# A change to a kernel

A Trainium2 kernel in raw Bass. Each change is traced through the code before it is run; then its result is given, and at the end why.

## The inputs

From the reference program:

~~~python
D_MODEL = 1024
BATCH = 1
SEQ = 512
DEPTH = 1
DEC_BATCH = 8
DEC_SEQ = 8
PAST_LEN = 256
PAGE_SIZE = 128
D_RNN = D_MODEL
LRU_BLOCKS = 16
LRU_BLOCK = D_RNN // LRU_BLOCKS
LRU_CONV = 4
LRU_C = 8.0
ATT_PATTERNS = ((128, 1), (512, 4), (2048, 16))
N_GROUPS = len(ATT_PATTERNS)
HEADS_PER_GROUP = 4
HEAD_DIM = 128
ATT_W = N_GROUPS * HEADS_PER_GROUP * HEAD_DIM
ATT_OUT = HEADS_PER_GROUP * HEAD_DIM
ATT_Q_BLOCK = 128
D_FF = 3 * D_MODEL
FFN_CONV = 3
N_IN = 2 * D_RNN + 3 * ATT_W + 2 * D_MODEL
IN_SPLITS = (D_RNN, 2 * D_RNN, 2 * D_RNN + ATT_W, 2 * D_RNN + 2 * ATT_W,
             2 * D_RNN + 3 * ATT_W, 2 * D_RNN + 3 * ATT_W + D_MODEL)
NORM_EPS = 1e-6
NEG_BIG = -1e30
kernel_name = 'hawk_dilated_swa_convffn_step'
~~~

The reference program's inputs, by name, type and shape:

~~~text
x_prompt: float32 [1, 512, 1024]
x_sample: float32 [8, 8, 1024]
state_lru_h: float32 [1, 8, 1024]
state_lru_conv: float32 [1, 8, 3, 1024]
cache_k_g0: float32 [1, 8, 128, 4, 128]
cache_v_g0: float32 [1, 8, 128, 4, 128]
cache_k_g1: float32 [1, 8, 256, 4, 128]
cache_v_g1: float32 [1, 8, 256, 4, 128]
cache_k_g2: float32 [1, 8, 256, 4, 128]
cache_v_g2: float32 [1, 8, 256, 4, 128]
state_ffn_conv: float32 [1, 8, 2, 6144]
norm1_g: float32 [1, 1024]
w_in: float32 [1, 1024, 8704]
conv_a_w: float32 [1, 4, 1024]
conv_a_b: float32 [1, 1024]
lru_wa: float32 [1, 16, 64, 64]
lru_ba: float32 [1, 1024]
lru_wx: float32 [1, 16, 64, 64]
lru_bx: float32 [1, 1024]
lru_lambda: float32 [1, 1024]
q_norm_g: float32 [1, 3, 128]
k_norm_g: float32 [1, 3, 128]
w_br_a: float32 [1, 1024, 1024]
w_br_b: float32 [1, 512, 1024]
w_out: float32 [1, 1024, 1024]
norm2_g: float32 [1, 1024]
w_up: float32 [1, 1024, 6144]
conv_f_w: float32 [1, 3, 6144]
conv_f_b: float32 [1, 6144]
w_down: float32 [1, 3072, 1024]
~~~

## The kernel

This version passes the check below. Parts that the changes do not touch are left out, as marked.

~~~python
from contextlib import ExitStack
import concourse.bass as bass
from concourse import mybir
F32 = mybir.dt.float32
F32R = mybir.dt.float32r
ALU = mybir.AluOpType
ACT = mybir.ActivationFunctionType
AX_X = mybir.AxisListType.X
P = 128
D = 1024
KT = D // P
SEQ = 512
NB, NT = 8, 8
NS = NB * NT
TOK = SEQ + NS
HALF = TOK // 2
PAST = 256
NG, NH, HD = 3, 4, 128
GW = NG * HD
AW = NG * NH * HD
# ... lines 21 to 23 left out
XA0, GA0, Q0, K0, V0, GTA0, GTB0 = 0, D, 2 * D, 2 * D + AW, 2 * D + 2 * AW, 2 * D + 3 * AW, 3 * D + 3 * AW
# ... lines 25 to 32 left out
STRIP, SLOTS = 32, 2
DIA = SLOTS * P + NT * SLOTS
CLS = (0, P, HALF, HALF + P)
V_CW, V_CB, V_BA, V_BX, V_LAM, V_N1, V_N2, V_SC, V_H0 = 0, 4, 5, 6, 7, 8, 9, 10, 34
V_N = 42
F_W, F_B, F_S, F_N = 0, 3, 4, 20
FPK, SPK = 6, 4
XPAD, XSEQ = 3, 3 + NT
XS0 = XPAD + SEQ
XW = XS0 + NB * XSEQ
LW = XW - XPAD
UPAD, USEQ = 2, 2 + NT
US0 = UPAD + SEQ
UW = US0 + NB * USEQ
CW = UW - UPAD
NRAW, NSPL = 3, 6
NTL = 5
NSLOT = 3 * NTL
U_GA = 9 * NH
U_LRU = U_GA + KT
U_BB = U_LRU + 3 * KT
U_BA = U_BB + KT
U_OUT = U_BA + KT
U_FFN = U_OUT + KT
U_ALL = U_FFN + 2 * FT + 3 * KT
NPAIR, NRND = FT, 3
PPR = NPAIR // NRND
def ring(u):
    return u % NSPL if u < U_GA else (u - U_GA) % 2
def parts(u):
    return u + 1 + 3 + (u >= U_BA)
def rows_tiles(t):
    return (t + 1) - (t + 1) // NTL
def up_unit(i):
    return U_FFN + 2 * i + KT * min((i - 1) // PPR if i else 0, NRND - 1)
def down_unit(r, m):
    pairs = min((r + 1) * PPR + 1, NPAIR)
    return U_FFN + 2 * pairs + KT * r + m
def ffn_steps():
    for i in range(NPAIR):
        yield "up", i, 0
        for r in range(NRND):
            if i == min((r + 1) * PPR, NPAIR - 1):
# ... lines 76 to 83 stand in the diff
    w_br_a = t["w_br_a"][0].rearrange("(k p) n -> p k n", p=P)
    w_br_b = t["w_br_b"][0].rearrange("(k p) n -> p k n", p=P)
    w_out = t["w_out"][0].rearrange("(k p) n -> p k n", p=P)
    w_up = t["w_up"][0].rearrange("(k p) n -> p k n", p=P)
    w_down = t["w_down"][0].rearrange("(k p) n -> p k n", p=P)
    out = t["out"]
    def cols(w, c, k0=0, kn=KT):
        return w[:, k0:k0 + kn, c:c + P]
    units = []
    for hp in range(NH):
        for base in (K0, Q0, V0):
            for g in range(NG):
                units.append(cols(w_in, base + (g * NH + hp) * HD))
    for m in range(KT):
        units.append(cols(w_in, GTA0 + m * P))
    for c in range(KT):
        units += [cols(w_in, XA0 + c * P), cols(w_in, GA0 + c * P), cols(w_in, GTB0 + c * P)]
    for m in range(KT):
        units.append(cols(w_br_b, m * P, 0, NH))
    for m in range(KT):
        units.append(cols(w_br_a, m * P))
    for m in range(KT):
        units.append(cols(w_out, m * P))
    for kind, i, m in ffn_steps():
        if kind == "up":
            assert up_unit(i) == len(units)
            units += [cols(w_up, i * P), cols(w_up, DFF + i * P)]
        else:
            assert down_unit(i, m) == len(units)
            units.append(cols(w_down, m * P, i * PPR, PPR))
    assert len(units) == U_ALL
    nkt = [u.shape[1] for u in units]
    x_rows = t["x_prompt"][0].rearrange("(i r) d -> r i d", r=NCLS)
    x_srows = t["x_sample"].rearrange("b t d -> (b t) d")
    ctx = ExitStack()
    with ctx:
        def sem(name):
            return ctx.enter_context(nc.semaphore(name))
        def at(start, name, shape, dt=F32):
            return nc.alloc_sbuf_tensor_at(name, shape, dt, offset=start)
        KB = 1024
        o_const = 16512
        o_vt = o_const + 1056
# ... lines 127 to 198 left out
        sg_a = at(o_r, "sg_a", [P, KT, TOK])
# ... lines 200 to 243 left out
        ps = [ctx.enter_context(nc.psum_tensor(f"ps{i}", [P, 1024], F32)) for i in range(4)]
        pu = [ps[1], ps[0]]
        acc = [p[:, :].rearrange("p (h n) -> p h n", h=2)[:, :, 0:HALF] for p in pu]
        TQ, SC, TRN = ps[1], ps[2], ps[3]
# ... lines 248 to 264 left out
        sc_ps, sc_read, mx_ready, p_ready, pT_ps, pT_ready = (sem(x) for x in ("sc_ps", "sc_read", "mx_ready", "p_ready", "pT_ps", "pT_ready"))
        o_ps, r_ready, o_ready, at_ps, at_ready = (sem(x) for x in ("o_ps", "r_ready", "o_ready", "at_ps", "at_ready"))
# ... lines 267 to 269 left out
        kcT_ps, kcT_used = sem("kcT_ps"), sem("kcT_used")
        kcT_rdy = [sem("kcT_rdy0"), sem("kcT_rdy1")]
        gw_zero, gw_in = sem("gw_zero"), sem("gw_in")
        l_link, xa_pad, xc_rdy, gate_ps, l_gr, gate_read = (sem(x) for x in ("l_link", "xa_pad", "xc_rdy", "gate_ps", "l_gr", "gate_read"))
        as_rdy, aa_rdy, a2_rdy, m2_rdy, mul_rdy, y_rdy, y_hi_rdy, y_lo_rdy = (sem(x) for x in ("as_rdy", "aa_rdy", "a2_rdy", "m2_rdy", "mul_rdy", "y_rdy", "y_hi_rdy", "y_lo_rdy"))
        lst_rdy, lst_ps, lrow_rdy, l_out = sem("lst_rdy"), sem("lst_ps"), sem("lrow_rdy"), sem("l_out")
        sga_rdy, mg_rdy, mg_hi_rdy, mg_lo_rdy = (sem(x) for x in ("sga_rdy", "mg_rdy", "mg_hi_rdy", "mg_lo_rdy"))
        x2_in, x2_ps, x2_cp, sq2_rdy, sq_added, sq2_hi_rdy, sq2_lo_rdy, sq2_used, x2_pad = (sem(x) for x in (
            "x2_in", "x2_ps", "x2_cp", "sq2_rdy", "sq_added", "sq2_hi_rdy", "sq2_lo_rdy", "sq2_used", "x2_pad"))
        ones_rdy = sem("ones_rdy")
        root2_rdy, rinv2_rdy, xg2_hi, xg2_lo = (sem(x) for x in ("root2_rdy", "rinv2_rdy", "xg2_hi", "xg2_lo"))
        u_pad, f_link, cg_rdy, gl_rdy, cv_rdy, gm_rdy, g_hi_rdy, g_lo_rdy = (sem(x) for x in ("u_pad", "f_link", "cg_rdy", "gl_rdy", "cv_rdy", "gm_rdy", "g_hi_rdy", "g_lo_rdy"))
        fst_rdy, fst_ps, frow_rdy, f_out = sem("fst_rdy"), sem("fst_ps"), sem("frow_rdy"), sem("f_out")
        yt_ps, yt_rdy, y_out = sem("yt_ps"), sem("yt_rdy"), sem("y_out")
        def diag(row):
            slots = row.rearrange("p (s n) -> p s n", n=P + NT)[:, :, 0:P]
            return slots.rearrange("p s (j n) -> p s j n", n=STRIP)[:, :, :, 0:NT]
        def strip(row, s, j):
            return row[:, s * P + j * STRIP:s * P + (j + 1) * STRIP]
        def strips(ap):
            used = ap.rearrange("p (j n) -> p j n", n=STRIP)[:, :, 0:SLOTS * NT]
            return used.rearrange("p j (s t) -> p s j t", t=NT)
        def by_batch(ap):
            return ap.rearrange("p (s j t) -> p s j t", s=SLOTS, t=NT)
        def halves(b):
            return b.rearrange("p (h n) -> p h n", h=2)
        def prompt(b):
            return halves(b)[:, :, 0:2 * P].rearrange("p h (r i) -> p h r i", r=2)
        def sample(b):
            return halves(b)[:, :, 2 * P:HALF].rearrange("p h (b t) -> p h b t", t=NT)
        def acc_prompt(a):
            return a[:, :, 0:2 * P].rearrange("p h (r i) -> p h r i", r=2)
        def acc_sample(a):
            return a[:, :, 2 * P:HALF].rearrange("p h (b t) -> p h b t", t=NT)
        def in_classes(b):
            return b.rearrange("p (i h r) -> p h r i", h=2, r=2)
        def group(b, w):
            return b.rearrange("p (g d) -> p g d", d=w)
        def gbank(tl):
            return ps[0][:, 512 * (tl % 2):512 * (tl % 2) + GW]
        def feature_bank(g):
            return TQ[:, 0:SEQ] if g == 0 else SC[:, 512 * (g - 1):512 * g]
        def sample_features(g):
            return TQ[:, SEQ + g * P:SEQ + g * P + NS]
        def o_bank():
            return TRN[:, 6 * P:7 * P]
        def oT_bank():
            return TRN[:, 7 * P:8 * P]
        def window(j):
            return STRIP * max(j - 1, 0)
        def key_bank(b):
            return TRN[:, 512 * (b % 2):512 * (b % 2) + 512]
        def seqs(ap, width):
            return ap.rearrange("p (b n) -> p b n", n=width)
        def done(eng, u):
            if u < U_GA:
                eng.wait_ge(tile_done, NTL * (u // 3 + 1))
            else:
                eng.wait_ge(unit_done, u - U_GA + 1)
        def freed(u):
            return (u - U_GA) // 2
        def taken(eng, u):
            eng.wait_ge(acc_free[u % 2], freed(u) + 1)
        block = ctx.enter_context(nc.Block())
        @block.sync
        def _(sp):
            def load(u):
                if u >= NRAW:
                    sp.wait_ge(lo_ready, parts(u - NRAW))
                if u == U_BA:
                    for k, s in ((slice(0, 4), raw_in[u % NRAW]), (slice(4, KT), raw_late)):
                        sp.dma_start(w_raw[:, u % NRAW, k, :], units[u][:, k, :]).then_inc(s, 16)
                    return
                sp.dma_start(w_raw[:, u % NRAW, 0:nkt[u], :], units[u]).then_inc(raw_in[u % NRAW], 16)
            def load_half(u, q):
                k = slice(4 * q, 4 * q + 4)
                sp.dma_start(w_raw[:, u, k, :], units[u][:, k, :]).then_inc((raw_in, raw_half)[q][u], 16)
            sp.dma_start(x_tok[:, 0, :], x_rows[0]).then_inc(x_in[0], 16)
            sp.dma_start(const[:, :], t["consts"][:, 0:C_PM]).then_inc(s_const, 16)
            for u in range(3):
                load_half(u, 0)
            sp.dma_start(x_tok[:, 1, :], x_rows[1]).then_inc(x_in[1], 16)
            for u in range(3):
                load_half(u, 1)
            for r in range(2, NCLS):
                sp.dma_start(x_tok[:, r, :], x_rows[r]).then_inc(x_in[r], 16)
            sp.dma_start(x_tok[0:NS, NCLS, :], x_srows).then_inc(x_in[NCLS], 16)
            for u in range(3, 6):
                load(u)
            sp.dma_start(masks[:, :], t["consts"][:, C_PM:C_N]).then_inc(s_mask, 16)
            for u in range(6, U_ALL):
                load(u)
            def store_y(m, n0, n1):
                sp.dma_start(out[0][0].rearrange("(n p) d -> p n d", p=P)[:, n0:n1, m * P:(m + 1) * P],
                             y_tok[:, n0:n1, m * P:(m + 1) * P]).then_inc(y_out, 16)
# ... lines 365 to 375 left out
        def _(pool):
# ... lines 377 to 412 left out
            def store(hp, kv, g):
                buf = v_tok if kv else k_tok
                o_p, o_s = out[4 + 2 * g + kv][0, 0], out[13 + 2 * g + kv]
                s = kv_out[2 * g + kv]
# ... lines 417 to 451 left out
            pool.wait_ge(at_ready, 5 * NH)
# ... lines 453 to 490 left out
        def _(pe):
# ... lines 492 to 533 left out
                    for i, (part, x) in enumerate(((0, x_hi), (0, x_lo), (1, x_hi))):
                        for a in range(2):
                            last = mm(pu[u % 2][:, 512 * a:512 * a + HALF], w[:, part, k, :],
                                      x[:, k, HALF * a:HALF * (a + 1)],
                                      start=(k == 0 and i == 0), stop=(k == n - 1 and i == 2))
                last.then_inc(unit_done, 1)
            def x_to_features(r):
                if r >= 2:
                    pe.wait_ge(h_lo_rdy, r)
                bank = TRN if r % 2 else TQ
                rows = NS if r == NCLS else P
                for c in range(KT):
                    if c == 0 or (r == 0 and c == KT // 2):
                        pe.wait_ge(x_norm, r + 2 if r else 1 + 2 * c // KT)
                    last = tr(bank[:, c * rows:(c + 1) * rows], x_tok[0:rows, r, c * P:(c + 1) * P], ident[0:rows, 0:rows])
                    if r == 0 and c == KT // 2 - 1:
                        last.then_inc(xT_ps, 1)
                last.then_inc(xT_ps, 1)
            def warm(n):
                for _ in range(n):
                    mm(TRN[:, 512:512 + GW], sq[:, 0:P], sq[:, :], start=True, stop=True)
            def vector_rows():
                pe.wait_ge(s_nat, 16 * 10)
                for c in range(KT):
                    last = tr(TRN[:, c * V_N:(c + 1) * V_N], nat_v[:, c * P:(c + 1) * P], ident[0:V_N, 0:V_N])
                last.then_inc(vt_ps, 1)
            def ffn_vector_rows(i):
                if i == 0:
                    pe.wait_ge(s_nat_f, 48)
                    pe.wait_ge(vt_ready, 1)
                n = FPK * F_N
                for g in range(4):
                    last = tr(TRN[:, 512 * i + g * n:512 * i + (g + 1) * n], nat_f[:, 4 * i + g, :], ident[0:n, 0:n])
                if i == 1:
                    last.then_inc(vt_ps, 1)
            def to_features(hp, kv, g):
                n = 6 * hp + NG * kv + g
                pe.wait_ge(scaled, n + 1)
                if g == 0:
                    if n:
                        pe.wait_ge(tq_rdy, n)
                        pe.wait_ge(tqs_rdy, 2 * hp + kv)
                    else:
                        pe.wait_ge(s_zero, 1)
                    if hp and not kv:
                        pe.wait_ge(sc_read, 5 * hp)
                buf = q_tok if kv else k_tok
                for r in range(NCLS):
                    tr(feature_bank(g)[:, r * P:(r + 1) * P], buf[:, r, g, :], ident)
                tr(TQ[:, SEQ + g * P:SEQ + (g + 1) * P], buf[:, NCLS, g, :], ident).then_inc(tq_ps, 1)
            def cached_keys_T(hp, b):
                n = hp * NB + b
                pe.wait_ge(kc_in[n // 2 % 2], 80 * (n // NKC + 1))
                if b == 0:
                    pe.wait_ge(vt_ready, 2)
                    if hp:
                        pe.wait_ge(at_ready, 5 * hp)
                if n >= 2:
                    pe.wait_ge(kcT_rdy[n % 2], n // 2)
                for i in range(4):
                    last = tr(key_bank(b)[:, i * P:(i + 1) * P], kc[:, n % NKC, i, :], ident)
                last.then_inc(kcT_ps, 1)
            def cached_scores(hp, s):
                n = hp * NB + 4 * s + 3
                for p in range(2):
                    pe.wait_ge(kcT_rdy[p], (n + 1) // 2)
                if s == 0:
                    pe.wait_ge(tq_rdy, 6 * hp + 6)
                    pe.wait_ge(tqs_rdy, 2 * hp + 2)
                for g, c0, cn in ((0, 0, P), (1, P, 2 * P), (2, 3 * P, P)):
                    for j in range(4):
                        last = mm(SC[j * STRIP:(j + 1) * STRIP, c0:c0 + cn], strip(dia[:, g, :], s, j), kcT[:, j, c0:c0 + cn],
                                  start=(s == 0 and g == 0), stop=(s == SLOTS - 1), skip_group_check=True)
                last.then_inc(kcT_used, 4)
                if s == SLOTS - 1:
                    for g in range(NG):
                        last = mm(SC[:, 512 + g * NS:512 + (g + 1) * NS], qb[:, g, :], kT[:, g, SEQ:TOK], start=True, stop=True)
                    last.then_inc(sc_ps, 1)
            def scores(hp, i):
                e, r = hp * 5 + i, i - 1
                pe.wait_ge(sc_read, e)
                if i == 1:
                    pe.wait_ge(tq_rdy, 6 * hp + 6)
                rows = slice(r * P, (r + 1) * P)
                keys = kT[:, 0, 0:SEQ].rearrange("p (c i) -> p c i", c=NCLS)
                for j in range(4):
                    mm(SC[j * STRIP:(j + 1) * STRIP, 0:2 * P].rearrange("p (c i) -> p c i", c=NCLS),
                       qT[:, 0, r * P + j * STRIP:r * P + (j + 1) * STRIP], keys[:, :, window(j):window(j) + NWK],
                       start=True, stop=True)
                mm(SC[:, 2 * P:3 * P], qT[:, 1, rows], kT[:, 1, rows], start=True, stop=True)
                mm(SC[:, 3 * P:4 * P], qT[:, 2, rows], kT[:, 2, rows], start=True, stop=True).then_inc(sc_ps, 1)
            def probs_T(hp, i):
                e = hp * 5 + i
# ... lines 627 to 635 stand in the diff
                    for g in range(NG):
                        last = tr(TRN[0:NS, 512 + g * P:512 + (g + 1) * P], prob[:, 512 + g * NS:512 + (g + 1) * NS], ident)
                last.then_inc(pT_ps, 1)
            def values(hp, i):
# ... lines 640 to 646 stand in the diff
                    srcs = [(probT[:, (1 + g) * P:(2 + g) * P], v_tok[:, r, g, :]) for g in (1, 2)]
                else:
                    pe.wait_ge(g_free, rows_tiles(NSLOT * hp + 13))
                    pe.wait_ge(smp_rdy, 3 * hp + 3)
                    pe.wait_ge(vc_in, 16 * (3 + NB) * (hp + 1))
                    srcs = [(p_new[:, g * P:(g + 1) * P], v_tok[:, NCLS, g, :]) for g in range(NG)]
                for n, (p_, v_) in enumerate(srcs):
                    mm(o_bank(), p_, v_, start=(n == 0), stop=(n == len(srcs) - 1), skip_group_check=True)
                if i:
                    for n in range(2):
                        for j in range(4):
                            last = mm(o_bank()[j * STRIP:(j + 1) * STRIP, :], strip(probT[:, n * P:(n + 1) * P], 0, j),
                                      vs[:, window(j) // STRIP, n, :], start=False, stop=(n == 1), skip_group_check=True)
                else:
                    for s in range(SLOTS):
                        for n in range(4):
                            for j in range(4):
                                last = mm(o_bank()[j * STRIP:(j + 1) * STRIP, :], strip(dia[:, n, :], s, j),
                                          vc[:, 4 * s + j, n, :], start=False, stop=(s == SLOTS - 1 and n == 3),
                                          skip_group_check=True)
                last.then_inc(o_ps, 1)
            def out_T(hp, i):
                e = hp * 5 + i
# ... lines 670 to 677 stand in the diff
                 "A": cached_scores, "B": lambda hp, s: cached_scores(hp - 1, 1), "S": lambda hp, i: scores(hp - 1, i),
                 "P": lambda hp, i: probs_T(hp - 1, i), "V": lambda hp, i: values(hp - 1, i),
                 "O": lambda hp, i: out_T(hp - 1, i), "X": lambda hp, r: x_to_features(r),
                 "N": lambda hp, i: vector_rows(), "F": lambda hp, i: ffn_vector_rows(i)}[step[0]](hp, int(step[1]))
            pe.wait_ge(warm_rdy, 1)
            warm(4)
            pe.wait_ge(s_const, 16)
            pe.wait_ge(s_rows, 48)
            for a in range(2):
                last = mm(SC[:, 512 * a:512 * a + 512], ones[0:1, :], g1_row[0:1, 512 * a:512 * a + 512], start=True, stop=True)
            last.then_inc(row_ps, 1)
            warm(2)
            x_to_features(0)
            mm(gbank(1), ones[0:1, :], gk_row[0:1, :], start=True, stop=True)
            tr(ps[0][:, 512 + GW:512 + GW + NG], nat_q[:, :], ident[0:NG, 0:NG]).then_inc(row_ps, 1)
            warm(1)
            for hp in range(NH):
                for s in range(NSLOT):
                    steps = dict(OWN_PE.get(s, {}))
                    if hp:
                        steps.update(NEXT_PE.get(s, {}))
                    elif s in X_AT:
                        steps[X_AT[s]] = f"X{s + 1}"
                    elif s == 6:
                        steps[2] = "N0"
                    elif s == 8:
                        steps.update({2: "F0", 5: "F1"})
                    row_tile(hp, s, steps, {0: 3, 4: 6} if hp == s == 0 else {})
            def steps_of(names):
                for step in names.split():
                    attend(NH, step)
            for m in range(KT):
                if m == 0:
                    pe.wait_ge(tq_rdy, 6 * NH)
                    pe.wait_ge(tqs_rdy, 2 * NH)
                if m == 1:
                    pe.wait_ge(g_free, rows_tiles(NSLOT * NH - 1))
                    pe.wait_ge(smp_rdy, 3 * NH)
                unit(U_GA + m, h_hi, h_lo, None, {k: (lambda names=names: steps_of(names)) for k, names in NEXT_PE.get(m, {}).items()})
            def gate_products(c):
                if c == 0:
                    pe.wait_ge(gw_in, 64)
                    pe.wait_ge(at_ready, 5 * NH)
# ... lines 721 to 860 left out
        def _(act):
            A = act.activation
            def hi_split(u):
# ... lines 864 to 866 left out
                if NSPL <= u < U_GA:
                    done(act, u - NSPL)
                elif u >= U_GA:
                    done(act, u - 2 if u >= U_GA + 2 else u - NSPL)
# ... lines 871 to 886 left out
            def x_hi(r):
                bank = TRN if r % 2 else TQ
# ... lines 889 to 964 left out
            def take_probs_T(hp, i):
# ... lines 966 to 969 left out
                if i:
                    A(probT[:, :], TRN[:, 0:4 * P], ACT.Copy).then_inc(pT_ready, 1)
                else:
                    act.wait_ge(smp_rdy, 3 * hp + 3)
                    for n in range(4):
                        A(diag(dia[:, n, :]), strips(TRN[:, n * P:(n + 1) * P]), ACT.Copy)
                    A(p_new[0:NS, :], TRN[0:NS, 512:512 + GW], ACT.Copy).then_inc(pT_ready, 1)
            def take_out(hp, i):
                e = hp * 5 + i
                act.wait_ge(at_ps, e + 1)
                if i:
                    A(att[:, hp, CLS[i - 1]:CLS[i - 1] + P], oT_bank(), ACT.Copy).then_inc(at_ready, 1)
                else:
                    A(sample(att[:, hp, :]), strips(oT_bank()), ACT.Copy).then_inc(at_ready, 1)
            def split_ahead(hp, s):
                if 1 <= s % NTL <= 3:
                    u = 3 * (3 * hp + s // NTL + 1) + s % NTL - 1
                    if u < U_GA + 2:
                        hi_split(u)
            act.dma_start(g1_row[:, :], t["norm1_g"]).then_inc(s_rows, 16)
            act.dma_start(gk_row[:, :], t["k_norm_g"].rearrange("o g d -> o (g d)")).then_inc(s_rows, 16)
            act.dma_start(nat_q[:, :], t["q_norm_g"][0]).then_inc(s_rows, 16)
            act.preload_act_table_set("sqrt_and_others")
            act.wait_ge(s_const, 16)
            x_stat(0)
            for u in range(3):
                hi_half(u, 0)
            x_hi(0)
            x_stat(1)
            for u in range(3):
                hi_half(u, 1)
            x_hi(1)
            x_stat(2)
            for hp in range(NH):
                for s in range(NSLOT):
                    tl = NSLOT * hp + s
                    prev = hp and s < 6
                    if hp == 0 and 1 <= s <= 2:
                        x_stat(s + 2)
                    if hp == 0 and 1 <= s <= 3:
                        x_hi(s + 1)
                    if hp == 0 and s == 4:
                        act.preload_act_table_set("natural_log_exp_and_others")
                    if tl:
# ... lines 1014 to 1023 stand in the diff
                    if s == 7:
                        key_features(hp, 0)
                        key_features(hp, 2)
                    if s == 12:
# ... lines 1028 to 1035 stand in the diff
                    if s in (10, 11):
                        take_cached_T(hp, 2 * s - 19)
                    if hp == 0 and s == 11:
                        softplus()
                    if s == 14:
                        for b in (5, 7):
                            take_cached_T(hp, b)
                    if prev and s < 5:
                        exps(hp - 1, s)
            def gate_raw(u, dst):
                done(act, u)
                A(halves(dst), acc[u % 2], ACT.Copy).then_inc(acc_free[u % 2], 1)
            def gate_tanh(u, dst):
                done(act, u)
                A(halves(dst), acc[u % 2], ACT.Tanh, scale=0.5).then_inc(acc_free[u % 2], 1)
            def att_hi_of(hp):
                A(att_hi[:, hp, :], att[:, hp, :], ACT.Copy).then_inc(at_hi_rdy, 1)
            for m in range(KT):
                if m == 0:
                    take_rows(NSLOT * NH - 1)
                if 1 <= m <= 5:
# ... lines 1057 to 1074 stand in the diff
                if c >= 2:
                    act.wait_ge(lst_rdy, c - 1)
                x = xa[:, c % 2, :]
                for a in range(2):
                    A(in_classes(x[:, XPAD:XS0])[:, a], acc_prompt(acc[u % 2])[:, a], ACT.Copy)
                A(seqs(x[:, XS0:XW], XSEQ)[:, :, XPAD:XSEQ].rearrange("p (h b) t -> p h b t", h=2),
                  acc_sample(acc[u % 2]), ACT.Copy).then_inc(acc_free[u % 2], 1)
            def gates(c):
                act.wait_ge(gate_ps, c + 1)
                if c:
                    act.wait_ge(y_rdy, c)
                def gate(i, dst, to, frm):
                    return A(halves(dst[to, :]), halves(ps[2 + i][frm, :])[:, :, 0:LW // 2], ACT.Tanh,
                             scale=0.5, bias=sp4[frm, 2 + i, c:c + 1])
                gate(0, g_r, slice(0, P), slice(0, P)).then_inc(l_gr, 1)
                gate(1, g_i, slice(0, LB), slice(LB, P))
                gate(1, g_i, slice(LB, P), slice(0, LB)).then_inc(gate_read, 1)
                act.wait_ge(l_gr, c + 1)
                A(a_a[:, :], g_r[:, :], ACT.Exp, scale=sp4[:, 1, c:c + 1], bias=sp4[:, 1, c:c + 1]).then_inc(aa_rdy, 1)
                A(a_s[:, :], g_r[:, :], ACT.Tanh, scale=sp4[:, 0, c:c + 1], bias=sp4[:, 0, c:c + 1]).then_inc(as_rdy, 1)
            def root(c):
                act.wait_ge(m2_rdy, c + 1)
                A(a_s[:, :], a_s[:, :], ACT.Sqrt).then_inc(mul_rdy, 1)
            def y_part(c):
                act.wait_ge(y_rdy, c + 1)
                A(y_hi[:, c, :], l_y[:, :], ACT.Copy).then_inc(y_hi_rdy, 1)
            act.wait_ge(at_lo_rdy, NH)
            for c in range(KT):
                u = U_LRU + 3 * c
                hi_split(u + 1)
                if c:
                    gate_tanh(u - 1, sg_b[:, c - 1, :])
                    root(c - 1)
                else:
                    gate_raw(U_LRU - 1, sg_a[:, KT - 1, :])
                hi_split(u + 2)
                xa_rows(c)
                if c:
                    y_part(c - 1)
                hi_split(u + 3)
                done(act, u + 1)
                if c >= 2:
                    act.wait_ge(y_rdy, c - 1)
                A(halves(ga[:, c % 2, :]), acc[(u + 1) % 2], ACT.Gelu_apprx_tanh).then_inc(acc_free[(u + 1) % 2], 1)
# ... lines 1119 to 1126 left out
            for m in range(KT):
                u = U_BA + m
                hi_split(u + 1)
                taken(act, U_GA + m)
                A(sg_a[:, m, :], sg_a[:, m, :], ACT.Sigmoid).then_inc(sga_rdy, 1)
# ... lines 1132 to 1199 left out
        def _(dve):
            STT, TT, TS = dve.scalar_tensor_tensor, dve.tensor_tensor, dve.tensor_scalar
            def lo_split(u):
                if u >= U_ALL:
                    return
                if u == U_BA:
                    for q in range(2):
                        k = slice(4 * q, 4 * q + 4)
                        dve.wait_ge(hi_ready, parts(u) - 1 + q)
                        TT(w_s[:, ring(u), 1, k, :], w_raw[:, u % NRAW, k, :], w_s[:, ring(u), 0, k, :],
                           ALU.subtract).then_inc(lo_ready, 1)
                    return
                dve.wait_ge(hi_ready, parts(u))
                TT(w_s[:, ring(u), 1, 0:nkt[u], :], w_raw[:, u % NRAW, 0:nkt[u], :],
                   w_s[:, ring(u), 0, 0:nkt[u], :], ALU.subtract).then_inc(lo_ready, 1)
# ... lines 1215 to 1218 left out
            def x_scale(r):
# ... lines 1220 to 1225 left out
                for c in (slice(0, D // 2), slice(D // 2, D)) if r == 0 else (slice(0, D),):
                    STT(x_tok[0:rows, r, c], x_tok[0:rows, r, c], xst[0:rows, 2, r:r + 1], SC[0:rows, c],
                        ALU.mult, ALU.mult).then_inc(x_norm, 1)
            def x_lo(r):
                bank = TRN if r % 2 else TQ
# ... lines 1231 to 1309 left out
            def middle_features(hp, kv):
                dve.wait_ge(tq_ps, 6 * hp + NG * kv + 2)
                if kv:
# ... lines 1313 to 1324 left out
            def mask_max(hp, i):
                e, r = hp * 5 + i, i - 1
                dve.wait_ge(sc_ps, e + 1)
                if e == 0:
                    dve.wait_ge(s_mask, 16)
                else:
                    dve.wait_ge(pT_ps, e)
                if e >= 4:
                    dve.wait_ge(o_ready, e - 3)
                st = stat[:, e % 4, :]
                if i:
                    n0, n1, m0, m1 = 2 * P, 2 * P, C_PM + (3 - r) * NWK, C_PM + 7 * NWK
                else:
                    n0, n1, m0, m1 = 4 * P, NG * NS, C_SM, C_SM + 4 * P
                for w, (s0, n, m) in enumerate(((0, n0, m0), (n0, n1, m1))):
                    last = dve.tensor_tensor_reduce(prob[:, s0:s0 + n], SC[:, s0:s0 + n],
                                                    masks[:, m - C_PM:m - C_PM + n], SCALE, -3e38, ALU.add, ALU.max,
                                                    st[:, w:w + 1])
                last.then_inc(sc_read, 1)
                dve.wait_ge(sc_read, e + 1)
                dve.tensor_reduce(st[:, 2:3], st[:, 0:2], AX_X, ALU.max, negate=True).then_inc(mx_ready, 1)
            def normed(hp, i):
                e = hp * 5 + i
                st = stat[:, e % 4, :]
                dve.wait_ge(p_ready, e + 1)
                dve.reciprocal(st[:, 4:5], st[:, 3:4]).then_inc(r_ready, 1)
                dve.wait_ge(r_ready, e + 1)
                dve.wait_ge(o_ps, e + 1)
                if e >= 2:
                    dve.wait_ge(at_ps, e - 1)
                TS(o_sb[:, e % 2, :], o_bank(), st[:, 4:5], None, ALU.mult).then_inc(o_ready, 1)
            def split_ahead(hp, s):
                if 1 <= s % NTL <= 3:
                    u = 3 * (3 * hp + s // NTL + 1) + s % NTL - 1
                    if u < U_GA + 2:
                        lo_split(u)
            dve.memset(sq[:, :], 1.0).then_inc(warm_rdy, 1)
            dve.memset(nrm[:, 0, :], 1.0)
            x_scale(0)
            for u in range(3):
                lo_half(u, 0)
            x_lo(0)
            x_scale(1)
            for u in range(3):
                lo_half(u, 1)
            gain_rows()
            x_lo(1)
            x_scale(2)
# ... lines 1373 to 1379 stand in the diff
                        x_lo(s + 1)
                    if s == 0 and hp:
                        sample_rows(hp - 1, 2)
                    if hp == 0 and s == 10:
                        dve.wait_ge(vt_ps, 2)
                        for a in range(2):
                            last = dve.tensor_copy(ft[:, :, :].rearrange("p (i g) r -> p g i r", i=FPK)[:, 4 * a:4 * a + 4],
                                                   TRN[:, 512 * a:512 * a + FT * F_N].rearrange("p (g r i) -> p g i r", i=FPK, r=F_N))
                        last.then_inc(vt_ready, 1)
                    if s in (5, 10):
                        sample_rows(hp, B - 1)
                        row_sums(hp, B - 1, NCLS)
                        sharpen(hp, B - 1)
                        if not prev:
# ... lines 1394 to 1407 stand in the diff
                        dve.wait_ge(vt_ps, 1)
                        dve.tensor_copy(vt[:, :, :], TRN[:, 0:KT * V_N].rearrange("p (c n) -> p c n", c=KT)).then_inc(vt_ready, 1)
                    if hp == 0 and s == 11:
                        softplus()
                    if s == 12:
                        middle_features(hp, 1)
                    if s == 11:
                        take_cached_T(hp, 2)
                    if s == 14:
                        for b in (4, 6):
                            take_cached_T(hp, b)
# ... lines 1419 to 1434 stand in the diff
            def linked(ins):
                ins.then_inc(l_link, 1)
                link[0] += 1
                dve.wait_ge(l_link, link[0])
            dve.wait_ge(gw_zero, 1)
            def conv(c):
                u = U_LRU + 3 * c
                x, y, v = xa[:, c % 2, :], xc[:, c % 2, :], vt[:, c, :]
                if c >= 2:
                    dve.wait_ge(lst_rdy, c - 1)
                dve.tensor_copy(seqs(x[:, XS0:XW], XSEQ)[:, :, 0:XPAD], seqs(v[:, V_SC:V_H0], 3)).then_inc(xa_pad, 1)
                dve.wait_ge(xa_pad, c + 1)
                taken(dve, u)
                linked(TS(y[:, :], x[:, 0:LW], v[:, V_CW:V_CW + 1], v[:, V_CB:V_CB + 1], ALU.mult, ALU.add))
                for i in (1, 2, 3):
                    ins = STT(y[:, :], x[:, i:i + LW], v[:, V_CW + i:V_CW + i + 1], y[:, :], ALU.mult, ALU.add)
                    if i < 3:
                        linked(ins)
                    else:
                        ins.then_inc(xc_rdy, 1)
            pads = lambda b: seqs(b[:, SEQ:LW], XSEQ)[:, :, XPAD - 1]
            def multiplier(c):
                dve.wait_ge(gate_read, c + 1)
                linked(STT(g_i[:, :], g_i[:, :], 1.0, xc[:, c % 2, :], ALU.add, ALU.mult))
                dve.wait_ge(as_rdy, c + 1)
                dve.wait_ge(a2_rdy, c + 1)
                STT(a_s[:, :], a_2[:, :], 1.0, a_s[:, :], ALU.add, ALU.mult).then_inc(m2_rdy, 1)
            def recur(c, before_scan=lambda: None, after_scan=lambda: None):
                dve.memset(pads(a_a[:, :]), 0.0)
                dve.wait_ge(mul_rdy, c + 1)
                linked(dve.memset(a_s[:, 0:1], 1.0))
                linked(STT(l_u[:, :], g_i[:, :], 0.5, a_s[:, :], ALU.mult, ALU.mult))
                linked(dve.tensor_copy(pads(l_u[:, :]), vt[:, c, V_H0:V_N]))
                before_scan()
                if c:
                    dve.wait_ge(lst_rdy, c)
                    dve.wait_ge(y_lo_rdy, c)
                linked(dve.tensor_tensor_scan(l_h[:, :], a_a[:, :], l_u[:, :], 0.0, ALU.mult, ALU.add))
                after_scan()
                g_ = ga[:, c % 2, :]
                taken(dve, U_LRU + 3 * c + 1)
                TT(prompt(l_y[:, :]), in_classes(l_h[:, 0:SEQ]), prompt(g_), ALU.mult)
                hs_ = seqs(l_h[:, SEQ:LW], XSEQ)[:, :, XPAD:XSEQ]
# ... lines 1478 to 1486 left out
            for c in range(KT):
                u = U_LRU + 3 * c
                lo_split(u + 1)
                if c:
                    recur(c - 1)
                lo_split(u + 2)
# ... lines 1493 to 1495 left out
                lo_split(u + 3)
# ... lines 1497 to 1502 left out
            def branch_a(m):
# ... lines 1504 to 1506 left out
                TT(halves(sg_a[:, m, :]), acc[u % 2], halves(sg_a[:, m, :]), ALU.mult).then_inc(acc_free[u % 2], 1)
                taken(dve, u)
                taken(dve, U_BB + m)
                STT(sg_b[:, m, :], sg_b[:, m, :], 0.5, sg_a[:, m, :], ALU.mult, ALU.add).then_inc(mg_rdy, 1)
# ... lines 1511 to 1513 left out
            lo_split(U_BB + 1)
            recur(KT - 1, lambda: (lo_split(U_BB + 2), branch_b(0)), lambda: (lo_split(U_BB + 3), branch_b(1)))
            y_rest(KT - 1)
            for m in range(3, KT - 1):
                lo_split(U_BB + m + 1)
                branch_b(m - 1)
            branch_b(KT - 2)
            lo_split(U_BA)
            dve.wait_ge(lst_rdy, KT)
            dve.wait_ge(y_lo_rdy, KT)
            for m in range(KT):
                lo_split(U_BA + m + 1)
# ... lines 1526 to 1530 left out
            lo_split(U_OUT + 1)
# ... lines 1532 to 1534 left out
            for c in range(KT):
                u = U_OUT + c
                dve.wait_ge(unit_done, u - U_GA + 1)
# ... lines 1538 to 1547 left out
                lo_split(u + 2)
# ... lines 1549 to 1558 left out
            def ffn_conv(i, j):
# ... lines 1560 to 1570 left out
                lo_split(u + 2)
# ... lines 1572 to 1597 left out
            for kind, i, m in ffn_steps():
# ... lines 1599 to 1602 left out
                else:
                    u = down_unit(i, m)
                    lo_split(u + 2)
# ... lines 1606 to 1660 left out
~~~

## The check

Each version is built for the chip and then run in the instruction-level simulator with its race detector on. The run must end, and the outputs must be finite and agree with the reference within bounds. A version can fail by a data race, a semaphore race, a deadlock, NaN or inf, wrong values, a read of memory that it has not written, or a refusal by the build. The simulator fills memory that was never written with NaN and refuses most reads of bytes that still belong to an earlier tile.

## Change 1, to the kernel above

~~~diff
--- before.py
+++ after.py
@@ -76,8 +76,8 @@
                 for m in range(KT):
                     yield "down", r, m
 OWN_PE = {7: {1: "K0 K1 K2"}, 10: {3: "T0 T1"}, 11: {3: "T2 T3"}, 12: {1: "Q0 Q1 Q2"}, 13: {3: "T4 T5"}, 14: {0: "A0", 4: "T6 T7"}}
-NEXT_PE = {0: {1: "B0"}, 1: {0: "P0 S1", 4: "V0"}, 2: {0: "P1 S2 O0", 4: "V1"}, 3: {0: "P2 S3 O1", 4: "V2"},
-           4: {0: "P3 S4 O2", 4: "V3"}, 5: {0: "P4", 2: "O3", 4: "V4"}, 6: {0: "O4"}}
+NEXT_PE = {0: {1: "B0"}, 1: {1: "P0 S1"}, 2: {1: "P1 V0 S2"}, 3: {1: "P2 O0 V1 S3"}, 4: {1: "P3 O1 V2 S4"},
+           5: {1: "P4 O2 V3"}, 6: {1: "O3 V4"}, 7: {0: "O4"}}
 X_AT = {0: 4, 1: 4, 2: 2, 3: 2}
 def build(nc, t):
     w_in = t["w_in"][0].rearrange("(k p) n -> p k n", p=P)
@@ -627,9 +627,8 @@
                 pe.wait_ge(p_ready, e + 1)
                 if e:
                     pe.wait_ge(pT_ready, e)
-                    pe.wait_ge(o_ready, e)
-                if e >= 2:
-                    pe.wait_ge(at_ready, e - 1)
+                    if i == 0:
+                        pe.wait_ge(o_ready, e)
                 for n in range(4):
                     last = tr(TRN[:, n * P:(n + 1) * P], prob[:, n * P:(n + 1) * P], ident)
                 if i == 0:
@@ -640,7 +639,7 @@
                 e, r = hp * 5 + i, i - 1
                 pe.wait_ge(pT_ready, e + 1)
                 if e:
-                    pe.wait_ge(at_ready, e)
+                    pe.wait_ge(o_ready, e)
                 if i:
                     if i == 1:
                         pe.wait_ge(vs_in, 16 * 6 * (hp + 1))
@@ -670,8 +669,6 @@
                 pe.wait_ge(o_ready, e + 1)
                 if e:
                     pe.wait_ge(at_ready, e)
-                if i < 4:
-                    pe.wait_ge(pT_ready, e + 2)
                 tr(oT_bank(), o_sb[:, e % 2, :], ident).then_inc(at_ps, 1)
             def attend(hp, step):
                 {"K": lambda hp, g: to_features(hp, 0, g), "Q": lambda hp, g: to_features(hp, 1, g), "T": cached_keys_T,
@@ -1014,10 +1011,8 @@
                         take_rows(tl - 1)
                     if prev and s:
                         take_probs_T(hp - 1, s - 1)
-                    if hp and s == 6:
-                        take_out(hp - 1, 4)
-                    if prev and s == 5:
-                        take_out(hp - 1, 3)
+                    if hp and 5 <= s <= 7:
+                        take_out(hp - 1, s - 3)
                     if s in (5, 10):
                         sample_stat(hp, s // 10)
                         root_of(hp, s // 10)
@@ -1028,8 +1023,8 @@
                         query_features(hp, 0)
                         query_features(hp, 2)
                         query_strips(hp)
-                    if prev and 2 <= s < 5:
-                        take_out(hp - 1, s - 2)
+                    if hp and 3 <= s < 5:
+                        take_out(hp - 1, s - 3)
                     split_ahead(hp, s)
                     if s == 10:
                         take_cached_T(hp, 0)
@@ -1057,18 +1052,21 @@
                     take_probs_T(NH - 1, m - 1)
                 if m:
                     hi_split(U_GA + m + 1)
-                if 2 <= m <= 6:
-                    take_out(NH - 1, m - 2)
+                if 3 <= m <= 7:
+                    take_out(NH - 1, m - 3)
+                if m:
+                    gate_raw(U_GA + m - 1, sg_a[:, m - 1, :])
                 if m < 5:
                     exps(NH - 1, m)
-                if m:
-                    gate_raw(U_GA + m - 1, sg_a[:, m - 1, :])
                 if m == 6:
-                    act.wait_ge(at_ready, 5 * NH)
+                    act.wait_ge(at_ready, 5 * (NH - 1))
                     for s in kv_out:
                         act.wait_ge(s, 32 * NH)
-                    for hp in range(NH):
+                    for hp in range(NH - 1):
                         att_hi_of(hp)
+                if m == 7:
+                    act.wait_ge(at_ready, 5 * NH)
+                    att_hi_of(NH - 1)
             def xa_rows(c):
                 u = U_LRU + 3 * c
                 done(act, u)
@@ -1373,7 +1371,7 @@
             for hp in range(NH):
                 for s in range(NSLOT):
                     B, r = divmod(s, NTL)
-                    prev = hp and s < 6
+                    prev = hp and s < 7
                     if hp == 0 and 1 <= s <= 2:
                         x_scale(s + 2)
                     if hp == 0 and 1 <= s <= 3:
@@ -1394,14 +1392,14 @@
                             scale_rows(hp, B - 1)
                     elif s and r and s < 10:
                         row_sums(hp, B, r - 1)
-                    if prev and s < 5:
-                        mask_max(hp - 1, s)
                     if s == 7:
                         middle_features(hp, 0)
                         sample_keys(hp)
                     split_ahead(hp, s)
-                    if prev and s:
-                        normed(hp - 1, s - 1)
+                    if prev and s < 5:
+                        mask_max(hp - 1, s)
+                    if prev and s >= 2:
+                        normed(hp - 1, s - 2)
                     if s == 5 and prev:
                         scale_rows(hp, 0)
                     if hp == 0 and s == 6:
@@ -1419,16 +1417,17 @@
             for m in range(KT):
                 if m == 0:
                     sample_rows(NH - 1, 2)
+                if m:
+                    lo_split(U_GA + m + 1)
                 if m < 5:
                     mask_max(NH - 1, m)
-                if m:
-                    lo_split(U_GA + m + 1)
-                if 1 <= m <= 5:
-                    normed(NH - 1, m - 1)
+                if 2 <= m <= 6:
+                    normed(NH - 1, m - 2)
                 if m == 6:
                     for s in kv_out:
                         dve.wait_ge(s, 32 * NH)
-                    for hp in range(NH):
+                if m >= 6:
+                    for hp in range(NH - 1) if m == 6 else (NH - 1,):
                         dve.wait_ge(at_hi_rdy, hp + 1)
                         TT(att_lo[:, hp, :], att[:, hp, :], att_hi[:, hp, :], ALU.subtract).then_inc(at_lo_rdy, 1)
             link = [0]
~~~

### Trace

1. Hunks in order.
- `NEXT_PE`: V0 moves from row 1 to row 2 and O0 from row 2 to row 3. Later V and O steps shift likewise, and O4 lands in row 7.
- `probs_T`: `o_ready >= e` is kept only for i == 0, and `at_ready >= e - 1` is removed (TRN).
- `values`: `at_ready >= e` becomes `o_ready >= e` (`o_bank()`).
- `out_T`: `pT_ready >= e + 2` is removed (`oT_bank()`).
- ACT main loop: `take_out(hp-1, s-3)` runs for s = 3..7.
- ACT tail: `take_out(NH-1, m-3)` for m = 3..7, `gate_raw` moves before `exps`, and `att_hi_of` is split over m = 6 and 7.
- DVE: `prev` covers s < 7, `mask_max` moves after `split_ahead`, and `normed` runs at s-2.
- DVE tail: `normed` at m-2, with `att_lo` split over m = 6 and 7.

2. Do the PE, ACT and DVE trips still meet? Take hp = 1, pair index 0.
- PE runs: row 0 B0; row 1 P0 S1; row 2 P1 V0 S2; row 3 P2 O0 V1 S3; row 4 P3 O1 V2 S4; row 5 P4 O2 V3; row 6 O3 V4; row 7 O4.
- ACT `take_probs_T(s-1)` for s = 1..5 matches P0..P4. `take_out` at s = 3, 4, 5, 6, 7 matches O0..O4.
- DVE `normed` at s = 2..6 matches V0..V4. Each index is covered once.

3. Deadlock through `mask_max`?
- `mask_max(1)` at s = 1 waits `sc_ps >= 2` and `pT_ps >= 1`. Both P0 and S1 sit in PE row 1.
- At e = 4 it waits `o_ready >= 1`, posted by `normed(0)` at s = 2, before s = 4. At e = 5 it waits `o_ready >= 2`, long past.
- `S2` waits `sc_read >= 2`, posted by `mask_max(1)`. V0 in front of it needs `pT_ready >= 1`, given by ACT at s = 1.
- No cycle appears in the printed lines.

4. Is `o_sb[:, e % 2]` reused too early? `normed(2)` at s = 4 waits `at_ps >= 1`, from O0 in row 3. `normed(4)` at s = 6 waits `at_ps >= 3`, from O2 in row 5. Closed by `dve.wait_ge(at_ps, e - 1)`. The `stat` slot e % 4 is held by `o_ready >= e - 3`.

5. The i == 0 transposes write TRN columns 512:896, over `o_bank()` at 768:896. For e = 5 `probs_T` waits `o_ready >= 5`. The previous take_out must be over too: `cached_keys_T` at b == 0 waits `at_ready >= 5 * hp`, earlier on PE than the next P0. That covers e = 5, 10 and 15.

6. For i >= 1 `probs_T` writes TRN 0:512, bank 0 of the pair. The accesses formerly waited on, `o_bank()` and `oT_bank()`, lie in columns 768:1024, bank 1. The dropped waits therefore cost nothing here; `pT_ready >= e` still protects bank 0 from ACT's read. The same reasoning covers `out_T`'s dropped `pT_ready >= e + 2`: trip e + 1 has i >= 1 and its copy reads bank 0.

7. `values` now.
- `o_bank()` is TRN[:, 768:896] and `oT_bank()` is TRN[:, 896:1024]. Each fp32 bank holds 512 columns, so both lie in TRN's second bank, on all four quadrants.
- Row 3: O0 writes `oT_bank()` and raises `at_ps` to 1. The next PE instructions are V1.
- V1 waits `pT_ready >= 2` and `o_ready >= 1`. The first comes from ACT `take_probs_T(1)` at s = 2. The second was already required by O0 itself (`o_ready >= e + 1` = 1).
- `vs_in` at i == 1 is a DMA count and says nothing of ACT's `take_out(0)`.
- The consumer of O0 is ACT `take_out(0)` at s = 3, after `take_probs_T(2)`: `A(sample(att...), strips(oT_bank()))`.

8. Does anything order that ACT read before V1's matmuls into 768:896? The removed `pe.wait_ge(at_ready, e)` did, with e = 1. Its replacement orders only the DVE read of `o_bank()`. The next wait on `at_ready` is in O1, row 4, after V1. S3's `sc_read` comes after V1. Nothing does.

9. Bytes are disjoint, so values are safe from overwrite, but the Trainium skill's PSUM page says a TensorE write beside a ScalarE read on one bank and quadrant collides even at disjoint columns, and that guards must go by bank × quadrant. The pair V1 / take_out(0) is such a conflict unless a left-out wait orders it. The same goes for V2 / take_out(1), V3 / take_out(2) and V4 / take_out(3) for each hp, and for the tail at m = 3..6.

10. A second pair: `normed(1)` on DVE reads `o_bank()` after `o_ps >= 2`, while ACT `take_out(0)` waits only `at_ps >= 1`. Formerly V1 could not start before take_out(0) had ended, so `o_ps` implied it. Now both reads of the second bank may overlap. Read against read collides as well on the chip.

11. Tail, m = 6. ACT formerly waited `at_ready >= 20` before every `att_hi_of`; now 15 suffices for hp 0..2. take_out(3) at m = 6 waits on O3, which PE issues before V4. V4 still reads `v_tok[:, 3]`. The waits on all `kv_out` stores before these writes suggest that `att_hi` may share bytes with the token buffers, but the allocations are left out, so no verdict rests here. DVE's `att_lo` comes after `normed(4)`, which waits `o_ps >= 20`, so V4 is over by then.

12. Tail counts: at m = 7 PE runs O4, ACT runs take_out(4), then `at_ready >= 20` and `att_hi_of(3)`; DVE waits `at_hi_rdy >= 4`. At m = 6 DVE waits 1..3, which ACT posts after at_ready 15. These close. `gate_products` still waits `at_ready >= 5 * NH` before using TRN.

13. Weighing: slot counts, reuse and progress hold. The unordered TensorE write and ScalarE read in TRN's second bank exists on every schedule. It would be met before any doubtful tail aliasing. The remaining doubt is whether the race detector treats same-bank, different-column accesses as conflicting. The forecast is a data race by PSUM bank conflict.

Verdict before the run: it fails with a data race (chance of passing: 27 in 100).

### Result

The version failed with a data race.

~~~text
PsumBankConflict: PSUM bank conflict (core 0): DVE READ(ps3) and the earlier Activation READ(ps3) both use PSUM bank 7, partitions 0-31, and nothing orders them: the earlier instruction is Activation instruction #107 and engine DVE is only synchronized with Activation instructions through #104.
Prior Instruction I-7606 : ACT Activation wait:S[at_ps]>=2 out=[dt.float32@att_80_set:[[2304, 128], [1, 128]]] in=[dt.float32@ps3_set+896:[[1024, 128], [1, 128]], 0, 1, 0] func=ActivationFunctionType.Copy  update:S[at_ready]++1
Current Instruction I-9155 : DVE TensorScalarPtr wait:S[at_ps]>=1 out=[dt.float32@o_sb_77_set:[[256, 128], [1, 128]]] in=[dt.float32@ps3_set+768:[[1024, 128], [1, 128]], dt.float32@stat_54_set+20:[[32, 128], [1, 1]]] op0=AluOpType.mult reverse0=False op1=AluOpType.bypass reverse1=False apply_transpose=False is_tensor_scalar_addr=False is_scalar_tensor_tensor=False is_tensor_tensor_scan=False negate_second_output=False  update:S[o_ready]++1
~~~

## Trying a fix

Step 10 found it: here DVE's `at_ps>=1` read of 768 is `normed` with e = 2, Activation's `at_ps>=2` read of 896 is `take_out` with e = 1. `values` must again wait `at_ready`, with each `take_out` ahead of `take_probs_T`. Step 11's att_hi writes likely need V4 over.

~~~diff
--- before.py
+++ after.py
@@ -640,5 +640,5 @@
                 pe.wait_ge(pT_ready, e + 1)
                 if e:
-                    pe.wait_ge(o_ready, e)
+                    pe.wait_ge(at_ready, e)
                 if i:
                     if i == 1:
@@ -1010,8 +1010,8 @@
                     if tl:
                         take_rows(tl - 1)
+                    if hp and 3 <= s <= 7:
+                        take_out(hp - 1, s - 3)
                     if prev and s:
                         take_probs_T(hp - 1, s - 1)
-                    if hp and 5 <= s <= 7:
-                        take_out(hp - 1, s - 3)
                     if s in (5, 10):
                         sample_stat(hp, s // 10)
@@ -1024,6 +1024,4 @@
                         query_features(hp, 2)
                         query_strips(hp)
-                    if hp and 3 <= s < 5:
-                        take_out(hp - 1, s - 3)
                     split_ahead(hp, s)
                     if s == 10:
@@ -1049,10 +1047,10 @@
                 if m == 0:
                     take_rows(NSLOT * NH - 1)
+                if 3 <= m <= 7:
+                    take_out(NH - 1, m - 3)
                 if 1 <= m <= 5:
                     take_probs_T(NH - 1, m - 1)
                 if m:
                     hi_split(U_GA + m + 1)
-                if 3 <= m <= 7:
-                    take_out(NH - 1, m - 3)
                 if m:
                     gate_raw(U_GA + m - 1, sg_a[:, m - 1, :])
@@ -1061,4 +1059,5 @@
                 if m == 6:
                     act.wait_ge(at_ready, 5 * (NH - 1))
+                    act.wait_ge(o_ps, 5 * NH)
                     for s in kv_out:
                         act.wait_ge(s, 32 * NH)
~~~

The chain `take_out(e-1)`, V(e), `normed(e)`, O(e) now orders every use of bank 7. `take_probs_T` likely waits for the previous V; with `take_out` left behind it, V1 would wait for ACT and ACT for V1. Moved ahead, `take_out(0)` needs only O0, which precedes V1. The `o_ps` wait needs V4, whose `at_ready` is posted earlier in the same trip. Left-out buffer overlaps remain the main risk, but the printed waits close. Chance of passing: 82 in 100.

The patched version passed the check.

The pass bears out the bank 7 order; the patched version was not run on a chip. The patch cures the fault but gives up V(e) starting before `take_out(e-1)` ends. "orders every use of bank 7" is false: odd `key_bank` tiles and the i == 0 transposes use it under other waits. The guard in `take_probs_T` and the buffers behind the `o_ps` wait are guesses at left-out lines; neither hunk was tested alone.

## Why change 1 failed

The PSUM page of the Trainium skill asks for an order between two engines in one bank × quadrant, even for two reads of disjoint columns; colliding ScalarE and VectorE reads raise the error and mostly return wrong data. Before the change, `at_ready >= e` in `values` held V(e) until `take_out(e-1)` had ended, and `o_ps` carried that order to `normed(e)`.

The trace in hindsight. The forecast was right. Steps 7 to 10 decided it: the removed `at_ready` wait, the shared bank, and the `o_ps` order lost with it.

Step 10 has the right kind of pair but the wrong first trip. "`normed(1)`… `take_out(0)`… may overlap" overlooks s = 3, where DVE's `lo_split` waits on `hi_ready`, posted by ACT's `hi_split` after `take_out(0)` (increment line left out, so likely). At s = 4 neither engine splits, so `normed(2)` against `take_out(1)` is the first exposed pair.

The V1 / `take_out(0)` write-read pair of steps 8 and 9 has no printed order, yet the message does not name it; it stays unconfirmed. The patched version orders both kinds of pair through `at_ready`.

The result settles step 13's doubt for two reads of different columns.

To carry over. When a PSUM wait is weakened because the columns are disjoint, list every engine that touches the same bank in the same quadrant, readers included, and check which of them got their order only through the removed wait.
